# A change to a kernel

A Trainium2 kernel in Tile. Each change is traced through the code before it is run; then its result is given, and at the end why.

## The inputs

From the reference program:

~~~python
D_MODEL = 1024
BATCH = 1
SEQ = 256
DEPTH = 2
CHUNK = 64
Q_BLOCK = 128
N_MEM = 256
EPS = 1e-6
F32 = jnp.float32
GLA_HEADS = 4
GLA_DK = 32
GLA_DV = 64
GLA_GATE_RANK = 16
GLA_GATE_TAU = 16.0
GLA_QK = GLA_HEADS * GLA_DK
GLA_V = GLA_HEADS * GLA_DV
S5_GROUPS = 16
S5_GROUP_CH = 16
S5_STATE = 64
S5_WIDTH = S5_GROUPS * S5_GROUP_CH
S5_DT_MIN = 1e-3
S5_DT_MAX = 1e-1
FOX_HEADS = 8
FOX_DH = 64
FOX_W = FOX_HEADS * FOX_DH
XA_HEADS = 4
XA_DH = D_MODEL // XA_HEADS
D_FF = 2816
N_BRANCH = 3
IN_SIZES = (GLA_QK, GLA_QK, GLA_V, GLA_V, GLA_GATE_RANK, S5_WIDTH, FOX_W, FOX_W, FOX_W, FOX_HEADS, N_BRANCH * D_MODEL)
D_IN = GLA_QK + GLA_QK + GLA_V + GLA_V + GLA_GATE_RANK + S5_WIDTH + 3 * FOX_W + FOX_HEADS + N_BRANCH * D_MODEL
kernel_name = 'hybrid_gla_s5_fox_macaron_sandwich'
~~~

The reference program's inputs, by name, type and shape:

~~~text
x: float32 [1, 256, 1024]
mem: float32 [1, 256, 1024]
ffn1_pre_g: float32 [2, 1024]
ffn1_w_gu: float32 [2, 1024, 5632]
ffn1_w_down: float32 [2, 2816, 1024]
ffn1_post_g: float32 [2, 1024]
mix_pre_g: float32 [2, 1024]
w_in: float32 [2, 1024, 5656]
gla_gate_w: float32 [2, 16, 128]
gla_gate_b: float32 [2, 128]
gla_norm_g: float32 [2, 256]
w_gla_up: float32 [2, 256, 1024]
s5_a_re: float32 [2, 16, 64]
s5_a_im: float32 [2, 16, 64]
s5_log_dt: float32 [2, 16]
s5_b_re: float32 [2, 16, 64, 16]
s5_b_im: float32 [2, 16, 64, 16]
s5_c_re: float32 [2, 16, 16, 64]
s5_c_im: float32 [2, 16, 16, 64]
s5_d: float32 [2, 256]
s5_glu_w: float32 [2, 256, 256]
s5_glu_b: float32 [2, 256]
w_s5_up: float32 [2, 256, 1024]
fox_f_b: float32 [2, 8]
w_fox_up: float32 [2, 512, 1024]
w_mix_out: float32 [2, 1024, 1024]
mix_post_g: float32 [2, 1024]
xa_pre_g: float32 [2, 1024]
xa_mem_g: float32 [2, 1024]
xa_w_q: float32 [2, 1024, 1024]
xa_w_kv: float32 [2, 1024, 2048]
xa_w_o: float32 [2, 1024, 1024]
xa_post_g: float32 [2, 1024]
ffn2_pre_g: float32 [2, 1024]
ffn2_w_gu: float32 [2, 1024, 5632]
ffn2_w_down: float32 [2, 2816, 1024]
ffn2_post_g: float32 [2, 1024]
~~~

## The kernel

This version passes the check below. Parts that the changes do not touch are left out, as marked.

~~~python
import math
from contextlib import ExitStack
import concourse.bass as bass
import concourse.tile as tile
from concourse import mybir
from concourse._compat import with_exitstack
F32 = mybir.dt.float32
F32R = mybir.dt.float32r
BF16 = mybir.dt.bfloat16
I32 = mybir.dt.int32
AF = mybir.ActivationFunctionType
ALU = mybir.AluOpType
AX = mybir.AxisListType
PSUM = bass.MemoryType.PSUM
L, D, SEQ, NMEM, DFF = 2, 1024, 256, 256, 2816
KT = D // 128
NFT = DFF // 128
EPS = 1e-6
NEG = -3.0e38
TWO_PI_A = 6.28125
TWO_PI_B = float.fromhex("0x1.fb4p-10")
TWO_PI_C = 2.0 * math.pi - TWO_PI_A - TWO_PI_B
ROUND = 12582912.0
E_F32 = 2.7182817459106445
E_REL = math.log(math.e / E_F32)
PI_IN = 3.1415925
WB = 7
WF = 5
HALF = 1024
WARM = 6
TAIL = 5
C_ID, C_FM, C_P2, C_HM, C_E4, C_END = 0, 128, 512, 520, 524, 556
PASSES = ((0, 0), (0, 1), (1, 0))
def full(t):
    return t if isinstance(t, bass.AP) else t[:]
def halves(ap):
    return [ap[:, n * 512:(n + 1) * 512] for n in range(2)]
def two(ap):
    return full(ap).rearrange("p (a b) -> p a b", a=2)
class Trunk:
    def __init__(self, ctx, tc, a):
        self.tc, self.nc, self.a = tc, tc.nc, a
        nc = self.nc
        self.per = ctx.enter_context(tc.tile_pool(name="per", bufs=1))
        self.wp = ctx.enter_context(tc.tile_pool(name="wp", bufs=WB, reuse_waits="tile"))
        self.mm = ctx.enter_context(tc.tile_pool(name="mm", bufs=4, space=PSUM))
        self.pa = ctx.enter_context(tc.tile_pool(name="pa", bufs=1, space=PSUM))
        self.dr = ctx.enter_context(tc.tile_pool(name="dr", bufs=2, space=bass.MemoryType.DRAM))
        self.tasks, self.credit, self.eager = [], 0.0, False
        per = self.per
        self.x = per.tile([128, 2, D], F32, name="x")
        self.cst = per.tile([128, C_END], F32, name="cst")
        self.mhalf = per.tile([128, 8], F32, name="mhalf")
        self.ebase = per.tile([128, 8], F32, name="ebase")
        self.er = per.tile([128, 8, 64], F32, name="er")
        self.ei = per.tile([128, 8, 64], F32, name="ei")
        self.rho = per.tile([128, 8, 64], F32, name="rho")
        self.col = per.tile([128, 40], F32, name="col")
        self.ident = self.cst[:, C_ID:C_ID + 128]
# ... lines 60 to 64 left out
        def add(ap, n=2048):
            for c in range(0, n, HALF):
                self.plan.append(ap[:, c:min(c + HALF, n)])
        def ffn(l, i):
            gu, dn = a[f"ffn{i}_gu"], a[f"ffn{i}_dn"]
            q = 0
            for j in range(NFT):
                add(gu[l, j])
                if j >= 4 and j % 2 == 0:
                    n = min(q + 2, NFT - TAIL)
                    for k in range(q, n):
                        add(dn[l, k], D)
                    q = n
            for k in range(q, NFT):
                add(dn[l, k], D)
            self.parts.append(len(self.plan))
# ... lines 81 to 89 left out
            def gate(b, c):
                add(a["w_cols"][l, 6 + 4 * b + c])
            def up(b, c):
                if b == 2:
                    add(a["w_fup"][l, c], 1024)
                else:
                    add(a["w_up"][l, b, c], 512)
# ... lines 97 to 119 left out
    def house(self, homes):
        at = self.parts.pop(0)
        for n, home in enumerate(homes):
            self.homes[at - len(homes) + n] = home
    def room(self, lag=0):
        return self.n_split < len(self.plan) and (self.n_split in self.homes or self.n_ring < WB - lag)
    def fetch(self, upto):
        while self.n_dma < min(upto, len(self.plan)):
            src = self.plan[self.n_dma]
            wf = self.wp.tile([128, HALF], F32, tag="wf", name="wf", bufs=WF)
            n = src.shape[1]
            self.nc.sync.dma_start(wf[:, 0:n], src)
            self.raw[self.n_dma] = (wf, n)
            self.n_dma += 1
    def split_next(self, eng=None, defer=False):
# ... lines 135 to 142 left out
        else:
            self.n_ring += 1
            h = self.wp.tile([128, HALF], F32R, tag="wh", name="wh")
            lo = self.wp.tile([128, HALF], F32R, tag="wl", name="wl")
# ... lines 147 to 151 left out
    def ahead(self, lag=1):
        while self.room(lag):
            self.split_next()
    def take(self):
        while self.n_split <= self.n_take:
            self.split_next()
        self.n_take += 1
        return self.ready.pop(self.n_take - 1)
    def free(self, n=1):
        for _ in range(n):
            self.n_ring -= self.n_free not in self.homes
            self.n_free += 1
    def start(self, gen, first=False):
        t = [gen, 0]
        self.tasks.insert(0 if first else len(self.tasks), t)
        return t
    def run_tasks(self, share=1.0):
        self.credit += share
        if self.credit < 1.0:
            return
        self.credit -= 1.0
        for t in list(self.tasks):
            t[1] -= 1
            if t[1] <= 0:
                try:
                    t[1] = next(t[0]) or 1
                except StopIteration:
                    self.tasks.remove(t)
    def finish(self, t):
        if t in self.tasks:
            for _ in t[0]:
                pass
            self.tasks.remove(t)
    def tick(self):
        if not self.eager:
            self.ahead()
        self.rest()
    def rest(self, share=1.0):
        self.run_tasks(share)
        if self.eager:
            self.ahead()
    def split(self, h, lo, src, eng=None, vector=False, defer=False):
        h = full(h)
        if vector:
            self.nc.vector.tensor_copy(h, src)
        else:
            self.nc.scalar.copy(h, src)
        def low():
            (eng or self.nc.vector).tensor_tensor(full(lo), src, h.bitcast(F32), op=ALU.subtract)
        if defer:
            return low
        low()
    def split_ps(self, h, lo, ps):
        h, src = full(h), full(ps)
        if len(h.shape) == 3:
            src = src.rearrange("p (a b) -> p a b", a=h.shape[1])
        self.split(h, lo, src)
    def mm3(self, out, lhs, rhs, start, stop):
        for n, (i, j) in enumerate(PASSES):
            self.nc.tensor.matmul(out, lhsT=lhs[i], rhs=rhs[j], start=start and n == 0, stop=stop and n == 2)
    def gain(self, src):
        g = self.per.tile([128, D], F32, tag="gain", name="gain", bufs=2)
        self.nc.sync.dma_start(g, src.partition_broadcast(128))
        return g
    def gains(self, *names):
        yield 4
        self.gp, *gn = [self.gain(src) for src in names]
        self.gn = gn[0] if gn else None
    def bank(self):
        return self.mm.tile([128, 512], F32, tag="mm", name="mm")
    def pbank(self, i):
        return self.pa.tile([128, 512], F32, tag=f"pa{i}", name="pa")
    def xt(self):
        h = self.per.tile([128, KT, 256], F32R, tag="xth", name="xth")
        lo = self.per.tile([128, KT, 256], F32R, tag="xtl", name="xtl")
        return h, lo
    def proj_cols(self, xt):
        xh, xl = xt
        ps = self.bank()
# ... lines 231 to 245 left out
        xh, xl = xt
        ps = [self.bank(), self.bank()]
# ... lines 248 to 262 left out
        ps = [self.bank(), self.bank()]
# ... lines 264 to 284 left out
    def acc_banks(self):
        return [[self.pbank(2 * t + n) for n in range(2)] for t in range(2)]
    def rows(self, banks, w, lhs, k, nk, t, ns=(0, 1)):
        tk = slice(t * 128, (t + 1) * 128)
        for n in ns:
            c = slice(n * 512, (n + 1) * 512)
            self.mm3(banks[t][n], (lhs[0][:, tk], lhs[1][:, tk]), (w[0][:, c], w[1][:, c]), k == 0, k == nk - 1)
    def rows_step(self, banks, lhs, k0, nk):
        for i in range(len(lhs)):
            w = self.take()
            for t in range(2):
                self.rows(banks, w, lhs[i], k0 + i, nk, t)
            self.free()
            self.tick()
    def tail(self, banks, lhs, k0, nk):
        n_last = nk - k0
        w = [self.take() for _ in range(n_last)]
        def go(t, *hooks):
            for n in range(2):
                for i in range(n_last):
                    for c, hook in hooks:
                        if c == n_last * n + i:
                            hook()
                    self.rows(banks, w[i], lhs[i], k0 + i, nk, t, (n,))
        return go, n_last
    def work(self):
        return self.per.tile([128, D], F32, tag="nw", name="nw", bufs=2)
    def sumsq(self, src, n, f=1.0):
        s = self.per.tile([128, 1], F32, tag=f"ss{n}", name="ss", bufs=4)
        jk = self.per.tile([128, 512], BF16, tag="junk", name="junk")
        self.nc.scalar.activation(jk, src, AF.Square, scale=math.sqrt(f / D), accum_out=s)
        return s
    def rstd(self, ss, eps):
        v = self.per.tile([128, 1], F32, tag="rv", name="rv", bufs=2)
        r = self.per.tile([128, 1], F32, tag="rr", name="rr", bufs=2)
        self.nc.vector.tensor_scalar(v, ss[0], ss[1], eps, op0=ALU.add, op1=ALU.add)
        self.nc.gpsimd.tensor_tensor(r, v, self.mhalf[:, 0:1], op=ALU.pow)
        return r
# ... lines 323 to 325 left out
        def square(n):
            ss.append(self.sumsq(banks[n], n, f))
        def times(n):
            self.nc.vector.tensor_tensor(halves(yg)[n], banks[n], halves(g)[n], op=ALU.mult)
        def second():
            square(1)
            r = self.rstd(ss, f * EPS)
            times(1)
            return yg, r
        return square, times, second
    def post2(self, t, yg, r):
        for o, xx in zip(halves(yg), halves(self.x[:, t])):
            self.nc.vector.scalar_tensor_tensor(xx, o, r, xx, op0=ALU.mult, op1=ALU.add)
    def pre1(self, src, g):
        i, gg = halves(src), halves(g)
        r = self.rstd([self.sumsq(x, n) for n, x in enumerate(i)], EPS)
        return i, gg, r
    def pre2(self, x, g, r):
        hn = self.work()
        for o, i, gg in zip(halves(hn), x, g):
            self.nc.vector.scalar_tensor_tensor(o, i, r, gg, op0=ALU.mult, op1=ALU.mult)
        return hn
    def turn(self, hn, q):
        ps = self.bank()
        for i in range(4):
            k = q * 4 + i
            self.nc.tensor.transpose(ps[:, i * 128:(i + 1) * 128], hn[:, k * 128:(k + 1) * 128], self.ident)
        return ps
    def pre3(self, t, q, ps, xt, vector=False):
        s = (slice(None), slice(q * 4, q * 4 + 4), slice(t * 128, (t + 1) * 128))
        self.split(xt[0][s], xt[1][s], ps[:].rearrange("p (a b) -> p a b", a=4), vector=vector)
    def turned(self, t, hn, xt):
        for q, ps in enumerate([self.turn(hn, q) for q in range(2)]):
            self.pre3(t, q, ps, xt)
    def boundary(self, banks, tail, half, width=None, fill=None):
        nc = self.nc
        go_tail, last = tail
        gpost, gpre = self.gp, self.gn
        self.ahead(0)
        go_tail(0)
        square, times, second = self.post1(banks[0], gpost, half)
        square(0)
        times(0)
        y0 = second()
        xt = self.xt()
        st = {}
        def turn(t, q):
            self.pre3(t, q, self.turn(st[t], q), xt)
        def early():
            self.post2(0, *y0)
            h0 = self.pre1(self.x[:, 0], gpre)
            st["p1"] = self.post1(banks[1], gpost, half)
            st["p1"][0](0)
            st[0] = self.pre2(*h0)
            st["p1"][1](0)
            turn(0, 0)
        self.free(last)
        go_tail(1, (2 * last - 1, early))
        p = self.turn(st[0], 1)
        y1 = st["p1"][2]()
        self.pre3(0, 1, p, xt)
        def late():
            self.post2(1, *y1)
            st[1] = self.pre2(*self.pre1(self.x[:, 1], gpre))
        if fill is not None:
            late()
            fill(0)
            fill(1)
            self.turned(1, st[1], xt)
            return xt, None
        ps, go = self.head(width)
        late()
        go(0, xt, (46, lambda: turn(1, 0)))
        turn(1, 1)
        go(1, xt)
        self.free(4)
        self.ahead()
        return xt, ps
    def store(self, banks, tail):
        nc, out = self.nc, self.a["out"]
        for t in range(2):
            tail[0](t)
            square, times, second = self.post1(banks[t], self.gp, True)
            square(0)
            times(0)
            y, r = second()
            for n, (o, xx) in enumerate(zip(halves(y), halves(self.x[:, t]))):
                nc.vector.scalar_tensor_tensor(xx, o, r, xx, op0=ALU.mult, op1=ALU.add)
                nc.sync.dma_start(out[t * 128:(t + 1) * 128, n * 512:(n + 1) * 512], xx)
    def first(self, g, width):
        V = self.nc.vector
        xt = self.xt()
        hn = [self.work() for _ in range(2)]
        r = [None, None]
        def factor(t):
            x = halves(self.x[:, t])
            ss = [self.sumsq(x[0], 0)]
            if t == 0:
                ss.append(self.per.tile([128, 1], F32, tag="ss1", name="ss", bufs=4))
                jk = halves(hn[1])[1]
                V.scalar_tensor_tensor(jk, x[1], 1.0 / D, x[1], op0=ALU.mult, op1=ALU.mult, accum_out=ss[1])
            else:
                ss.append(self.sumsq(x[1], 1))
            r[t] = self.rstd(ss, EPS)
        def times(t, n):
            V.scalar_tensor_tensor(halves(hn[t])[n], halves(self.x[:, t])[n], r[t], g[n], op0=ALU.mult, op1=ALU.mult)
# ... lines 432 to 445 left out
        def early():
            self.pre3(1, 0, self.turn(hn[1], 0), xt)
            times(1, 1)
# ... lines 449 to 454 left out
    def ffn(self, xt, ps, pool, extra=None):
        nc = self.nc
        hs = [None] * NFT
        def two_halves():
            t = pool.tile([128, 2, HALF], F32R, tag="e0", name="we")
            return t[:, 0], t[:, 1]
        self.house((two_halves, lambda: [pool.tile([128, HALF], F32R, tag=n, name="we") for n in ("e1", "e2")]))
        def split_h(j, src):
            hh = pool.tile([128, 256], F32R, tag="hh", name="hh", bufs=6)
            hl = pool.tile([128, 256], F32R, tag="hl", name="hl", bufs=6)
            self.split(hh, hl, src)
            hs[j] = (hh, hl)
        def act(gate, up, n):
            sil = pool.tile([128, n], F32, tag=f"sil{n}", name="sil", bufs=2)
            nc.scalar.activation(sil, gate, AF.Silu)
            h = pool.tile([128, n], F32, tag=f"h{n}", name="h", bufs=2)
            nc.vector.tensor_tensor(h, sil, up, op=ALU.mult)
            return h
        def first_tiles():
            for j, p in enumerate(ps):
                h = [act(p[:, t * 256:t * 256 + 128], p[:, t * 256 + 128:t * 256 + 256], 128) for t in range(2)]
                yield 2
                pt = self.bank()
                for t in range(2):
                    nc.tensor.transpose(pt[:, t * 128:(t + 1) * 128], h[t], self.ident)
                split_h(j, pt[:, 0:256])
        self.start(first_tiles())
        acc = None
        q = 0
        for j in range(2, NFT):
            p = self.proj_cols(xt)
            split_h(j, act(p[:, 0:256], p[:, 256:512], 256))
            self.run_tasks()
            if extra is not None and j == 3:
                self.start(extra())
            if j >= 4 and j % 2 == 0:
                if acc is None:
                    acc = self.acc_banks()
                n = min(2 * q + 2, NFT - TAIL)
                self.rows_step(acc, hs[2 * q:n], 2 * q, NFT)
                q += 1
        return acc, self.tail(acc, hs[n:], n, NFT)
    def s5_setup(self, l, pool):
        nc, a = self.nc, self.a
        V, G, S, T = nc.vector, nc.gpsimd, nc.scalar, nc.tensor
        col = self.col
        nc.sync.dma_start(col, a["cols"][l])
        ct = pool.tile([128, 2, 8, 32], F32, tag="ct", name="ct")
        nc.sync.dma_start(ct, a["s5_ct"][l])
        bt = pool.tile([128, 2, 8, 32], F32, tag="bt", name="bt")
        nc.sync.dma_start(bt, a["s5_bt"][l])
        n = [0]
        def t8(*shape):
            n[0] += 1
            return pool.tile([128] + list(shape or (8,)), F32, tag=f"s{n[0]}", name=f"s{n[0]}")
        def tt(o, x, y, op, eng=V):
            eng.tensor_tensor(o, x, y, op=op)
            return o
        def exp1(x):
            e, c = t8(), t8()
            G.tensor_tensor(e, self.ebase, x, op=ALU.pow)
            V.tensor_scalar(c, x, E_REL, 1.0, op0=ALU.mult, op1=ALU.add)
            return e, c
# ... lines 518 to 540 left out
        S.activation(sh, r, AF.Sin, scale=0.5)
# ... lines 542 to 585 left out
        def times(x, k, m):
            return x.unsqueeze(2).to_broadcast([128, 8, m, 32]), k.rearrange("p k j -> p j k").unsqueeze(
                3).to_broadcast([128, 8, m, 32])
        wa = pool.tile([128, 2, 8, 4, 32], F32, tag="e0", name="wa")
        w1, w2 = [pool.tile([128, 8, 4, 32], F32, tag=n, name=n) for n in ("e1", "e2")]
# ... lines 591 to 598 left out
        m2 = self.m2 = self.per.tile([128, 2, 8, 128], F32, tag="m2", name="m2")
        m3 = self.m3 = self.per.tile([128, 2, 8, 4, 32], F32, tag="m3", name="m3")
        m1 = self.m1 = self.per.tile([128, 8, 4, 32], F32, tag="m1", name="m1")
# ... lines 602 to 614 left out
        ps = self.bank()
# ... lines 616 to 620 left out
        hk = pool.tile([128, 2, 4, 32], F32, tag="hk", name="hk")
        V.transpose(hk[:].rearrange("p q k h -> p (q k h)"), ps[:, 0:256])
        yield
        dd = pool.tile([128, 2, 32], F32, tag="dd", name="dd")
# ... lines 625 to 627 left out
        for s in range(4):
            for r in range(4):
                S.copy(m1[32 * s:32 * s + 32, r:r + 5:4, 0:4 - s], hk[32 * r:32 * r + 32, :, s:4])
            yield
        er, ei = self.er, self.ei
        V.memset(er[:, :, 0:1], 1.0)
        V.memset(ei[:, :, 0:1], 0.0)
        for k in range(6):
            m = 1 << k
            cb = cs[:, k + 2, :].unsqueeze(2).to_broadcast([128, 8, m])
            sb = sn[:, k + 2, :].unsqueeze(2).to_broadcast([128, 8, m])
            lo, hi = slice(0, m), slice(m, 2 * m)
            y1, y2 = u1[:, :, lo], u2[:, :, lo]
            tt(y1, er[:, :, lo], cb, ALU.mult)
# ... lines 642 to 648 left out
    def gla_gates(self, l, psm, com, pool):
        nc, a, col = self.nc, self.a, self.col
        V, S = nc.vector, nc.scalar
        def tl(shape, name):
            return pool.tile(shape, F32, tag=name, name=name)
        z, gd = self.gz, tl([128, 256], "dg")[0:16]
        S.copy(gd, psm[0:16, 0:256])
        S.activation(z[32:40, 256:512], psm[32:40, 0:256], AF.Identity, bias=col[32:40, 5:6])
        yield
        pz = self.pbank(0)
        nc.tensor.matmul(pz[:, 0:256], lhsT=self.gw, rhs=gd, start=True, stop=True)
        S.activation(z[:, 0:256], pz[:, 0:256], AF.Identity, bias=col[:, 4:5])
        zz = self.per.tile([128, D], F32, tag="gain", name="zz", bufs=2)
        ze, zu, zl = zz[:, 0:512], zz[:, 512:1024], tl([128, 512], "zl")
        self.zeu = ze, zu
        S.activation(ze, z, AF.Abs)
        S.activation(ze, ze, AF.Exp, scale=-1.0)
        V.tensor_scalar(z, z, 0.0, None, op0=ALU.min)
        yield
        V.tensor_scalar(zu, ze, 1.0, None, op0=ALU.add)
        S.activation(zl, zu, AF.Ln)
        V.scalar_tensor_tensor(zu, zu, -1.0, ze, op0=ALU.add, op1=ALU.subtract)
        yield
        V.tensor_tensor(z, z, zl, op=ALU.subtract)
        V.tensor_tensor(z, z, zu, op=ALU.add)
# ... lines 674 to 676 left out
        self.fc = com.tile([128, 256], F32, tag="fc", name="fc")
        V.tensor_tensor_scan(self.fc[32:40], self.scan0[32:40, 1:2].to_broadcast([8, 256]), z[32:40, 256:512], 0.0,
                             op0=ALU.mult, op1=ALU.add)
        eg, ieg, dg = tl([128, 256], "eg"), tl([128, 256], "ieg"), tl([128, 256], "dg")
        S.activation(eg, g, AF.Exp, scale=1.0 / 16.0)
        S.activation(ieg, g, AF.Exp, scale=-1.0 / 16.0)
        g3 = g[:].rearrange("p (c i) -> p c i", c=4)
        V.tensor_tensor(dg[:].rearrange("p (c i) -> p c i", c=4), g3[:, :, 63:64].to_broadcast([128, 4, 64]), g3,
                        op=ALU.subtract)
        S.activation(dg, dg, AF.Exp, scale=1.0 / 16.0)
        self.ge = (eg, ieg, dg)
    def gla(self, l, psm, vg, sgg, com, pool):
# ... lines 689 to 691 left out
        nc, ident = self.nc, self.ident
        V, S, G, T = nc.vector, nc.scalar, nc.gpsimd, nc.tensor
        eg, ieg, kd = self.ge
        def tl(shape, name):
            return pool.tile(shape, F32, tag=name, name=name)
        hm = self.cst[:, C_HM:C_HM + 4]
        kie, keg, ae = tl([128, 256], "g"), self.zeu[0][:, 0:256], tl([128, 3], "ae")
        V.tensor_tensor(kd, ks, kd, op=ALU.mult)
        V.tensor_tensor(kie, ks, ieg, op=ALU.mult)
        V.tensor_tensor(keg, ks, eg, op=ALU.mult)
# ... lines 702 to 710 left out
        for e in (eg, ieg):
            V.tensor_tensor(e, qs, e, op=ALU.mult)
            qb.append(self.per.tile([128, 4, 256], F32, tag="nw", name="qb", bufs=2))
# ... lines 714 to 763 left out
        V.tensor_reduce(ov, o8, axis=AX.X, op=ALU.add)
# ... lines 765 to 776 left out
        goh = com.tile([128, 2, 256], F32R, tag="goh", name="goh")
        gol = com.tile([128, 2, 256], F32R, tag="gol", name="gol")
        self.split_ps(goh, gol, pot)
        self.gla_out = (goh, gol, 2)
    def s5(self, l, com):
        nc, u4 = self.nc, self.u4
        V, S, T = nc.vector, nc.scalar, nc.tensor
        m1, m2, m3 = self.m1, self.m2, self.m3
        er, ei, rho = (x[:].rearrange("p j c -> p (j c)") for x in (self.er, self.ei, self.rho))
        def tt(o, x, y, op):
            V.tensor_tensor(o, x, y, op=op)
# ... lines 788 to 792 left out
        z = self.per.tile([128, 2, 512], F32, tag="gain", name="z5", bufs=2)
        w = com.tile([128, 512], F32, tag="w5", name="w5")
# ... lines 795 to 801 left out
        py = self.pbank(2)
# ... lines 803 to 808 left out
        xs = self.per.tile([128, 2, 8, 64], F32, tag="m2", name="xs")
# ... lines 810 to 830 left out
        V.tensor_scalar(y2, y2, 0.044715, 1.0, op0=ALU.mult, op1=ALU.add)
        tt(y2, y2, py, ALU.mult)
        S.activation(w, y2, AF.Tanh, scale=math.sqrt(2.0 / math.pi))
        yield
        V.scalar_tensor_tensor(yu, w, 1.0, py, op0=ALU.add, op1=ALU.mult)
        yv = com.tile([128, 4, 2, 64], F32, tag="suh", name="yv")
        yd = self.dr.tile([128, 512], F32, tag="yd", name="yd")
# ... lines 838 to 856 left out
        soh = com.tile([128, 2, 256], F32R, tag="sul", name="soh")
        sol = com.tile([128, 2, 256], F32R, tag="suh", name="sol")
# ... lines 859 to 864 left out
    def fox_tiles(self, q, pool):
        nc, a = self.nc, self.a
        fq = pool.tile([128, 4, 256], F32, tag="fq", name="fq")
        fk = pool.tile([128, 4, 256], F32, tag="fk", name="fk")
        nc.sync.dma_start(fq[64:128], a["onehot"][0:64, 4 * q:4 * q + 4])
        nc.sync.dma_start(fk[64:128], a["onehot"][64:128, 4 * q:4 * q + 4])
        return fq, fk
    def fox_proj(self, fqk, xt):
        S, V = self.nc.scalar, self.nc.vector
        fcb = self.fc[32:40].unsqueeze(1).to_broadcast([8, 4, 256])
        for dst, sc in zip(fqk, (-0.125, 1.0)):
            ps = two(self.proj_cols(xt))
            for hh in range(2):
                S.activation(dst[0:64, hh:hh + 3:2], ps[64 * hh:64 * hh + 64], AF.Copy, scale=sc)
            if sc == 1.0:
                V.tensor_copy(dst[64:72], fcb)
            else:
                V.tensor_scalar(dst[96:104], fcb, -1.0, None, op0=ALU.mult)
            self.rest()
    def fox(self, q, fqk, fv, out, pool):
        nc = self.nc
        V, S, T = nc.vector, nc.scalar, nc.tensor
        fq, fk = fqk
        spans = ((0, slice(0, 128)), (1, slice(128, 384)))
        lms, pts = {}, {}
        def tl(shape, name):
            return pool.tile(shape, F32, tag=name, name=name, bufs=2)
        def logits(i):
            lg = self.pbank(0)
            T.matmul(lg[:, 0:128], lhsT=fq[:, i, 0:128], rhs=fk[:, i, 0:128], start=True, stop=True)
            T.matmul(lg[:, 128:384], lhsT=fq[:, i, 128:256], rhs=fk[:, i], start=True, stop=True)
            lm, nm, sm = tl([128, 512], "lm")[:, 0:384], tl([128, 2], "nm"), tl([128, 2], "sm")
            for b, c in spans:
                V.tensor_tensor_reduce(lm[:, c], self.fmask[:, c], lg[:, c], scale=1.0, scalar=3e38, op0=ALU.add, op1=ALU.min, accum_out=nm[:, b:b + 1])
                S.activation(lm[:, c], lm[:, c], AF.Exp, scale=-1.0, bias=nm[:, b:b + 1], accum_out=sm[:, b:b + 1])
            lms[i] = (lm, sm)
        def scale(i):
            lm, sm = lms[i]
            V.reciprocal(sm, sm)
            for b, c in spans:
                V.tensor_scalar(lm[:, c], lm[:, c], sm[:, b:b + 1], None, op0=ALU.mult)
        def turn(i):
            lm, _ = lms.pop(i)
            pt = self.pbank(1)
            for n in range(3):
                T.transpose(pt[:, n * 128:(n + 1) * 128], lm[:, n * 128:(n + 1) * 128], self.ident)
            pts[i] = tl([128, 512], "ptn")[:, 0:384]
            S.copy(pts[i], pt[:, 0:384])
        def values(i):
            pf = self.bank()
            ps = [pts.pop(i), pts.pop(i + 1)]
            for n in range(2):
                for h, p in enumerate(ps):
                    c = slice((4 * q + i + h) * 64, (4 * q + i + h) * 64 + 64)
                    o = pf[64 * h:64 * h + 64]
                    T.matmul(o[:, 128 * n:256], lhsT=fv[:, n, c], rhs=p[:, 256:384] if n else p[:, 0:256],
                             start=n == 0, stop=n == 1)
            hp = (4 * q + i) // 2
            self.split_ps(out[0][:, hp], out[1][:, hp], pf[:, 0:256])
# ... lines 924 to 934 left out
    def s5_load(self, l, psu, com):
        nc, a = self.nc, self.a
        su = com.tile([128, 4, 2, 64], F32, tag="suh", name="su")
        for q in range(2):
            nc.scalar.copy(su[:, :, q], psu[:, q * 256:(q + 1) * 256].rearrange("p (c s) -> p s c", s=4))
        self.u4 = com.tile([128, 8, 64], F32, tag="sul", name="u4")
        ud = self.dr.tile([128, 512], F32, tag="ud", name="ud")
        nc.sync.dma_start(ud, su[:].rearrange("p s q c -> p (s q c)"))
        ud = ud[:].rearrange("(r g) (s n) -> s g r n", r=4, s=4)
        for s in range(4):
            nc.sync.dma_start(self.u4[32 * s:32 * s + 32].rearrange("g (r q) c -> g r (q c)", r=4), ud[s])
        self.glw = com.tile([128, 2, 256], F32, tag="glw", name="glw")
        nc.sync.dma_start(self.glw, a["s5_glu"][l])
        self.hb = com.tile([128, 2], F32, tag="hb", name="hb")
        nc.vector.tensor_scalar(self.hb, self.col[:, 2:4], 0.5, None, op0=ALU.mult)
    def mixer(self, l, xt, pvr, com):
        tc, nc = self.tc, self.nc
        V, S, G = nc.vector, nc.scalar, nc.gpsimd
        fox = tuple(com.tile([128, 4, 256], F32R, tag=n, name=n) for n in ("foh", "fol"))
        fx = self.fox_tiles(0, com)
        with tc.tile_pool(name=f"gla_{l}", bufs=1, reuse_waits="tile") as gp:
            self.scan0 = gp.tile([128, 256], F32, tag="scan0", name="scan0")
            nc.sync.dma_start(self.scan0, self.a["scan0"].partition_broadcast(128))
            self.gmask = gp.tile([128, 256], I32, tag="gmask", name="gmask")
            nc.sync.dma_start(self.gmask, self.a["gmask"])
            self.gz = gp.tile([128, 512], F32, tag="z", name="z")
            V.memset(self.gz[:, 256:512], 0.0)
            vg = gp.tile([128, 2, 256], F32, tag="vg", name="vg")
            sgg = gp.tile([128, 2, 256], F32, tag="sgg", name="sgg")
            xh, xl = xt
            wh, wl = self.take()
            psm = self.bank()
            for k in range(KT):
                w = slice(k * 64, (k + 1) * 64)
                self.mm3(psm[0:64, 0:256], (wh[:, w], wl[:, w]), (xh[:, k, :], xl[:, k, :]), k == 0, k == KT - 1)
            self.free()
            gla = self.start(self.gla(l, psm, vg, sgg, com, gp))
            self.run_tasks()
            self.ahead()
            for t in range(2):
                S.copy(vg[:, t], pvr[t][:, 0:256])
                sg = gp.tile([128, 256], F32, tag="g", name="sg")
                S.activation(sg, pvr[t][:, 256:512], AF.Tanh, scale=0.5)
                V.scalar_tensor_tensor(sgg[:, t], sg, 1.0, pvr[t][:, 256:512], op0=ALU.add, op1=ALU.mult)
            self.eager = True
            pqk = self.proj_cols(xt)
            qs = gp.tile([128, 256], F32, tag="qs", name="qs")
            ks = gp.tile([128, 256], F32, tag="ks", name="ks")
            S.activation(qs, pqk[:, 0:256], AF.Copy, scale=32.0 ** -0.5)
            S.copy(ks, pqk[:, 256:512])
            self.qk = qs, ks
            self.rest()
# ... lines 987 to 991 left out
            fv = com.tile([128, 2, 512], F32, tag="fv", name="fv")
            pv = self.proj_rows(xt)
            for t in range(2):
                S.copy(fv[:, t], pv[t])
            self.rest()
            f0 = self.start(self.fox(0, fx, fv, fox, com), True)
            gts = [self.gates(xt, com) for _ in range(2)]
            self.finish(gla)
        late = tc.tile_pool(name=f"late_{l}", bufs=1, reuse_waits="tile")
        lp = late.__enter__()
        acc = lp.tile([128, 4, 512], F32, tag="acc", name="acc")
# ... lines 1003 to 1022 left out
    def gates(self, xt, pool):
        ps = self.proj_cols(xt)
        gt = pool.tile([128, 512], F32, tag="gt", name="gt", bufs=2)
        self.nc.scalar.activation(gt, ps, AF.Tanh, scale=0.5)
        self.rest()
        return gt
    def up(self, branch, ahead=True):
        oh, ol, nk = branch
        w = self.take()
# ... lines 1032 to 1041 left out
    def merge2(self, b, c0, gts, branch, acc):
        V = self.nc.vector
        for c, gt in zip((c0, c0 + 1), gts):
            pu = self.up(branch)
            if b == 0:
                V.scalar_tensor_tensor(acc[:, c], gt, 1.0, pu, op0=ALU.add, op1=ALU.mult)
            else:
                V.scalar_tensor_tensor(gt, gt, 1.0, pu, op0=ALU.add, op1=ALU.mult)
                self.nc.gpsimd.tensor_tensor(acc[:, c], acc[:, c], gt, op=ALU.add)
            self.run_tasks(branch[2] / 4)
    def merge_last(self, gts, branch, acc):
        V, S = self.nc.vector, self.nc.scalar
        mt = self.xt()
        prev = None
        for c in range(5):
            if c < 4:
# ... lines 1058 to 1062 left out
            if c:
                sl = slice(2 * c - 2, 2 * c)
                V.scalar_tensor_tensor(mt[1][:, sl], two(acc[:, c - 1]), 0.5, mt[0][:, sl].bitcast(F32),
                                       op0=ALU.mult, op1=ALU.subtract)
            if c < 4:
                V.tensor_tensor(acc[:, c], acc[:, c], gt, op=ALU.add)
                self.nc.scalar.activation(mt[0][:, 2 * c:2 * c + 2], two(acc[:, c]), AF.Copy, scale=0.5)
        return mt
    def xa_mem(self, l, com):
        ms = [com.tile([128, D], F32, tag=n, name="mem") for n in ("fq", "fk")]
        for t in range(2):
            self.nc.sync.dma_start(ms[t], self.a["mem"][t * 128:(t + 1) * 128])
        gm = com.tile([128, D], F32, tag="fv", name="gm")
        self.nc.sync.dma_start(gm, self.a["xa_mem_g"][l].partition_broadcast(128))
        yield 6
        self.mem = ms
        for m in ms:
            r = self.rstd([self.sumsq(x, n) for n, x in enumerate(halves(m))], EPS)
            yield
            for x, g in zip(halves(m), halves(gm)):
                self.nc.vector.scalar_tensor_tensor(x, x, r, g, op0=ALU.mult, op1=ALU.mult)
            yield
    def xa_mem_t(self, mt):
        for t in range(2):
            self.turned(t, self.mem[t], mt)
            yield
    def xa_softmax(self, h, qt, kt, pts, com, pool):
        V, S, T = self.nc.vector, self.nc.scalar, self.nc.tensor
        yield
        lg = self.pbank(h % 2)
        for t in range(2):
            for k in range(2):
                tk = slice(t * 128, (t + 1) * 128)
                self.mm3(lg[:, t * 256:(t + 1) * 256], [q[:, k, tk] for q in qt],
                         [kk[h // 2][:, 2 * (h % 2) + k] for kk in kt], k == 0, k == 1)
        nm = pool.tile([128, 2], F32, tag="nm", name="nm", bufs=2)
        sm = pool.tile([128, 2], F32, tag="sm", name="sm", bufs=2)
        V.tensor_reduce(nm, two(lg), axis=AX.X, op=ALU.max, negate=True)
        p = com.tile([128, 512], F32, tag="gt", name="p", bufs=2)
        for t in range(2):
            c = slice(t * 256, (t + 1) * 256)
            S.activation(p[:, c], lg[:, c], AF.Exp, bias=nm[:, t:t + 1], accum_out=sm[:, t:t + 1])
        yield
        V.reciprocal(sm, sm)
        for t in range(2):
            c = slice(t * 256, (t + 1) * 256)
            V.tensor_scalar(p[:, c], p[:, c], sm[:, t:t + 1], None, op0=ALU.mult)
        yield
        pp = self.pbank(2 + h % 2)
        for m in range(2):
            for t in range(2):
                T.transpose(pp[:, m * 256 + t * 128:m * 256 + t * 128 + 128],
                            p[:, t * 256 + m * 128:t * 256 + m * 128 + 128], self.ident)
        tags = (("lm", 2), ("ptn", 2)) if h < 2 else ((("suh", 1), ("sul", 1)), (("m1", 1), ("glw", 1)))[h - 2]
        pts[h] = [(self.per if n == "m1" else com).tile([128, 2, 256], F32R, tag=n, name="pt", bufs=b) for n, b in tags]
        self.split_ps(*pts[h], pp)
    def xa_value(self, h, v, pt, ot):
        po = self.bank()
        for i in range(2):
            e = slice(h * 256 + i * 128, h * 256 + i * 128 + 128)
            for m in range(2):
                self.mm3(po[:, i * 256:(i + 1) * 256], [x[m][h // 2][:, e.start % 512:e.start % 512 + 128] for x in v],
                         [x[:, m] for x in pt], m == 0, m == 1)
        self.split_ps(ot[0][:, 2 * h:2 * h + 2], ot[1][:, 2 * h:2 * h + 2], po)
    def xa(self, xt, mt, kt, com, lp, pool):
        S, V = self.nc.scalar, self.nc.vector
# ... lines 1129 to 1132 left out
        self.house([lambda ns=ns: [com.tile([128, HALF], F32R, tag=n, name="we") for n in ns]
                    for ns in (("foh", "fol"), ("fq", "fk"))])
        for h in range(4):
            qt = [com.tile([128, 2, 256], F32R, tag=n, name="qT") for n in ("goh", "gol")]
# ... lines 1137 to 1141 left out
        vh = lp.tile([128, 2, D], F32R, tag="acc", name="v")
        vl = com.tile([128, 2, 512], F32R, tag="fv", name="v")
        vl = [[vl[:, t], lp.tile([128, 512], F32R, tag="gt", name="v", bufs=2)] for t in range(2)]
# ... lines 1145 to 1164 left out
    def xa_values(self, hs, v, pts, ot):
        for h in hs:
            self.xa_value(h, v, pts[h], ot)
            yield
    def xa_key(self, q, mt, kt):
        c = slice(2 * (q % 2), 2 * (q % 2) + 2)
        self.split_ps(*[k[q // 2][:, c] for k in kt], self.proj_cols(mt))
    def run(self, depth=L):
# ... lines 1173 to 1176 left out
        zero = zero.rearrange("p a b -> p (a b)").bitcast(BF16)
        warm = self.bank()
        ones = self.ei[0:1, 0:2].rearrange("p a b -> p (a b)")
        nc.vector.memset(ones, 1.0)
        row = self.per.tile([128, D], F32, tag="gain", name="gain", bufs=2)[0:1]
        nc.sync.dma_start(row, a["ffn1_pre_g"][0:1])
        gn = [self.pbank(2), self.pbank(3)]
        for i in range(WARM):
            nc.tensor.matmul(warm, lhsT=zero[:, 0:128], rhs=zero, start=i == 0, stop=i == WARM - 1)
            if i == 3:
                for p, rr in zip(gn, halves(row)):
                    nc.tensor.matmul(p, lhsT=ones, rhs=rr, start=True, stop=True)
        for xx, src in zip(halves(self.x[:, 0]), halves(a["x"][:, 0])):
            nc.sync.dma_start(xx, src)
        nc.sync.dma_start(self.ident, a["cst"][:, C_ID:C_ID + 128])
        self.fetch(2)
        nc.sync.dma_start(self.x[:, 1], a["x"][:, 1])
        nc.vector.memset(self.mhalf, -0.5)
        nc.vector.memset(self.ebase, E_F32)
        self.fetch(WF)
        nc.sync.dma_start(self.cst[:, C_ID + 128:], a["cst"][:, C_ID + 128:])
        xt, ps = self.first(gn, 256)
        for l in range(depth):
            self.start(self.gains(a["ffn1_post_g"][l], a["mix_pre_g"][l]))
            self.gw = self.per.tile([16, 128], F32, tag="gw", name="gw")
            nc.sync.dma_start(self.gw, a["gla_gate_w"][l])
            with tc.tile_pool(name=f"f1_{l}", bufs=1, reuse_waits="tile") as pool:
                acc, tail = self.ffn(xt, ps, pool, lambda: self.s5_setup(l, pool))
                xt, ps = self.boundary(acc, tail, True, width=512)
            with tc.tile_pool(name=f"mx_{l}", bufs=1, reuse_waits="tile") as com:
                late, lp, acc, gts = self.mixer(l, xt, ps, com)
                with tc.tile_pool(name=f"xa_{l}", bufs=1, reuse_waits="tile") as pool:
                    mt = tuple(self.per.tile([128, KT, 256], F32R, tag=n, name="mt") for n in ("m2", "m3"))
                    xt = self.merge_last(gts, self.s5_out, acc)
                    mem = self.start(self.xa_mem_t(mt))
                    banks = self.acc_banks()
                    pairs = [(xt[0][:, k], xt[1][:, k]) for k in range(KT)]
                    def mix_home():
                        t = lp.tile([128, 2, HALF], F32R, tag="acc", name="we")
                        return t[:, 0], t[:, 1]
                    self.house((mix_home, lambda: [p.tile([128, HALF], F32R, tag=n, name="we")
                                                   for p, n in ((self.per, "m1"), (com, "fv"))]))
                    for k in range(0, KT - TAIL, 2):
                        self.rows_step(banks, pairs[k:min(k + 2, KT - TAIL)], k, KT)
                    self.finish(mem)
                    tail = self.tail(banks, pairs[KT - TAIL:], KT - TAIL, KT)
                    kt = [[com.tile([128, 4, 256], F32R, tag=n, name="kT") for n in ns] for ns in (("foh", "fol"), ("fq", "fk"))]
                    xt, _ = self.boundary(banks, tail, False, fill=lambda q: self.xa_key(q, mt, kt))
                    self.start(self.gains(a["xa_post_g"][l], a["ffn2_pre_g"][l]))
                    banks, tail = self.xa(xt, mt, kt, com, lp, pool)
                    xt, ps = self.boundary(banks, tail, False, width=256)
                late.__exit__(None, None, None)
            end = l + 1 == depth
            self.start(self.gains(a["ffn2_post_g"][l], *([] if end else [a["ffn1_pre_g"][l + 1]])))
            with tc.tile_pool(name=f"f2_{l}", bufs=1, reuse_waits="tile") as pool:
                acc, tail = self.ffn(xt, ps, pool)
                if end:
                    self.store(acc, tail)
                else:
                    xt, ps = self.boundary(acc, tail, True, width=256)
@with_exitstack
def trunk_kernel(ctx: ExitStack, tc: tile.TileContext, aps):
    trunk = Trunk(ctx, tc, aps)
    with tc.manual_schedule():
        trunk.run()
def _layout(inp):
# ... lines 1243 to 1245 left out
    def cols(w):
        n = w.shape[2] // 128
        k = w.shape[1] // 128
        return w.reshape(L, k, 128, n, 128).transpose(0, 3, 2, 1, 4)
    def chunks(w):
        n = w.shape[2] // 256
        return np.ascontiguousarray(w.reshape(L, KT, 128, n, 256).transpose(0, 3, 2, 1, 4)).reshape(L, n, 128, 2048)
    def rows(w):
        return np.ascontiguousarray(
            w.reshape(L, -1, 2, 128, w.shape[2]).transpose(0, 1, 3, 2, 4)).reshape(L, -1, 128, 2 * w.shape[2])
    def rows4(w):
        return np.ascontiguousarray(
            w.reshape(L, -1, 4, 128, w.shape[2]).transpose(0, 1, 3, 2, 4)).reshape(L, -1, 128, 4 * w.shape[2])
    o["x"] = np.ascontiguousarray(f["x"].reshape(2, 128, D).transpose(1, 0, 2))
    o["mem"] = np.ascontiguousarray(f["mem"].reshape(NMEM, D))
    for i in (1, 2):
        gu = f[f"ffn{i}_w_gu"].reshape(L, KT, 128, 2, NFT, 128).transpose(0, 4, 2, 1, 3, 5)
        o[f"ffn{i}_gu"] = np.ascontiguousarray(gu).reshape(L, NFT, 128, 2048)
        o[f"ffn{i}_dn"] = f[f"ffn{i}_w_down"].reshape(L, NFT, 128, D)
    w = f["w_in"]
    sizes = [("gq", 128), ("gk", 128), ("gv", 256), ("gr", 256), ("gd", 16), ("su", 256), ("fq", 512), ("fk", 512),
             ("fv", 512), ("ff", 8), ("gates", 3072)]
    p, at = {}, 0
    for name, n in sizes:
        p[name] = w[:, :, at:at + n]
        at += n
    o["w_cols"] = chunks(np.concatenate([p[n] for n in ("gq", "gk", "su", "fq", "fk", "gates")], axis=2))
    small = np.zeros((L, D, 64), np.float32)
    small[:, :, 0:16] = p["gd"]
    small[:, :, 32:40] = p["ff"]
    o["w_small"] = np.ascontiguousarray(small.reshape(L, KT, 128, 64).transpose(0, 2, 1, 3)).reshape(L, 128, 512)
    o["w_gvr"] = rows4(np.concatenate([p["gv"], p["gr"]], axis=2))
    o["w_fv"] = rows4(p["fv"])
    gu_, su_, fu_ = f["w_gla_up"], f["w_s5_up"], f["w_fox_up"]
    o["w_up"] = np.stack([np.ascontiguousarray(
        cols(x).reshape(L, 4, 2, 128, 2, 128).transpose(0, 1, 3, 2, 4, 5)).reshape(L, 4, 128, 512)
        for x in (gu_, su_)], axis=1)
    o["w_fup"] = np.ascontiguousarray(
        cols(fu_).reshape(L, 4, 2, 128, 4, 128).transpose(0, 1, 3, 2, 4, 5)).reshape(L, 4, 128, 1024)
    o["w_mix"] = rows(f["w_mix_out"])
    o["xa_q"] = chunks(f["xa_w_q"])
    o["xa_k"] = chunks(f["xa_w_kv"][:, :, :D])
    o["xa_v"] = np.concatenate([rows4(f["xa_w_kv"][:, :, D + n * 512:D + (n + 1) * 512]) for n in range(2)], axis=1)
    o["xa_o"] = rows(f["xa_w_o"])
    for n in ("ffn1_pre_g", "ffn1_post_g", "mix_pre_g", "mix_post_g", "xa_pre_g", "xa_mem_g", "xa_post_g",
              "ffn2_pre_g", "ffn2_post_g", "gla_norm_g", "gla_gate_w"):
        o[n] = np.ascontiguousarray(f[n])
    pair = [4 * (j % 2) + j // 2 for j in range(8)]
    col = np.zeros((L, 128, 40), np.float32)
    col[:, :, 32:34] = f["s5_d"].reshape(L, 8, 32)[:, pair].reshape(L, 2, 128).transpose(0, 2, 1)
    col[:, :, 2:4] = f["s5_glu_b"].reshape(L, 2, 128).transpose(0, 2, 1)
    col[:, :, 4] = f["gla_gate_b"]
    col[:, 32:40, 5] = f["fox_f_b"]
    col[:, :, 8:16] = f["s5_a_re"].reshape(L, 8, 128)[:, pair].transpose(0, 2, 1)
    col[:, :, 16:24] = f["s5_a_im"].reshape(L, 8, 128)[:, pair].transpose(0, 2, 1)
    col[:, :, 24:32] = np.repeat(f["s5_log_dt"].reshape(L, 8, 2)[:, pair], 64, axis=2).transpose(0, 2, 1)
    o["cols"] = col
    bt = np.zeros((L, 2, 64, 2, 8, 2, 16), np.float32)
    ct = np.zeros((L, 2, 64, 2, 8, 2, 16), np.float32)
    for i, (b, c) in enumerate((("s5_b_re", "s5_c_re"), ("s5_b_im", "s5_c_im"))):
        bb = f[b].reshape(L, 8, 2, 64, 16)[:, pair]
        cc = f[c].reshape(L, 8, 2, 16, 64)[:, pair]
        for g in range(2):
            bt[:, g, :, i, :, g, :] = bb[:, :, g].transpose(0, 2, 1, 3)
            ct[:, g, :, i, :, g, :] = cc[:, :, g].transpose(0, 3, 1, 2)
    o["s5_bt"] = bt.reshape(L, 128, 2, 8, 32)
    o["s5_ct"] = ct.reshape(L, 128, 2, 8, 32)
    o["s5_glu"] = np.ascontiguousarray(f["s5_glu_w"].reshape(L, 2, 128, 256).transpose(0, 2, 1, 3))
    cst = np.zeros((128, C_END), np.float32)
    r = np.arange(128)
    cst[:, C_ID:C_ID + 128] = np.eye(128)
    for c in (0, 256):
        cst[:, C_FM + c:C_FM + c + 128] = np.where(r[:, None] >= r[None, :], 0.0, -NEG)
    o["scan0"] = (np.arange(256) % 64 != 0).astype(np.float32)
    cst[:, C_P2:C_P2 + 8] = (2.0 ** np.arange(8))[None, :]
    cst[:, C_E4:C_E4 + 32] = r[:, None] % 32 == np.arange(32)[None, :]
    cst[:, C_HM:C_HM + 4] = r[:, None] // 32 == np.arange(4)[None, :]
    o["cst"] = cst
    o["gmask"] = np.ascontiguousarray(
        np.tile((np.arange(64)[None, :] >= (r % 64)[:, None]).astype(np.int32), (1, 4)))
# ... lines 1326 to 1331 left out
def kernel(**inputs):
# ... lines 1333 to 1339 left out
    for name, a in _layout(inputs).items():
        arrays[f"in_{name}"] = a
        aps[name] = nc.dram_tensor(f"in_{name}", a.shape, _mybir.dt.from_np(a.dtype), kind="ExternalInput").ap()
    aps["out"] = nc.dram_tensor("out_x", (SEQ, D), F32, kind="ExternalOutput").ap()
# ... lines 1344 to 1348 left out
~~~

## The check

Each version is built for the chip and then run in the instruction-level simulator with its race detector on. The run must end, and the outputs must be finite and agree with the reference within bounds. A version can fail by a data race, a semaphore race, a deadlock, NaN or inf, wrong values, a read of memory that it has not written, or a refusal by the build. The simulator fills memory that was never written with NaN and refuses most reads of bytes that still belong to an earlier tile. Tile gives a tile its slot at its first write; tiles of one tag take their slots in the order in which the code first writes them, while other ready work may be reordered; a deadlock over slots is found when the kernel is built.

## Change 1, to the kernel above

~~~diff
--- before.py
+++ after.py
@@ -652,8 +652,11 @@
         def tl(shape, name):
             return pool.tile(shape, F32, tag=name, name=name)
         z, gd = self.gz, tl([128, 256], "dg")[0:16]
-        S.copy(gd, psm[0:16, 0:256])
-        S.activation(z[32:40, 256:512], psm[32:40, 0:256], AF.Identity, bias=col[32:40, 5:6])
+        S.copy(gd, psm[64:80, 0:256])
+        S.copy(z[32:40, 256:512], psm[96:104, 0:256])
+        V.tensor_tensor(gd, gd, psm[0:16, 0:256], op=ALU.add)
+        V.scalar_tensor_tensor(z[32:40, 256:512], psm[32:40, 0:256], col[32:40, 5:6], z[32:40, 256:512],
+                               op0=ALU.add, op1=ALU.add)
         yield
         pz = self.pbank(0)
         nc.tensor.matmul(pz[:, 0:256], lhsT=self.gw, rhs=gd, start=True, stop=True)
@@ -961,12 +964,13 @@
             V.memset(self.gz[:, 256:512], 0.0)
             vg = gp.tile([128, 2, 256], F32, tag="vg", name="vg")
             sgg = gp.tile([128, 2, 256], F32, tag="sgg", name="sgg")
-            xh, xl = xt
             wh, wl = self.take()
             psm = self.bank()
-            for k in range(KT):
-                w = slice(k * 64, (k + 1) * 64)
-                self.mm3(psm[0:64, 0:256], (wh[:, w], wl[:, w]), (xh[:, k, :], xl[:, k, :]), k == 0, k == KT - 1)
+            for k in range(0, KT, 2):
+                for n, (i, j) in enumerate(PASSES):
+                    for o in range(2):
+                        nc.tensor.matmul(psm[0:64, 0:256], lhsT=(wh, wl)[i][:, (k + o) * 64:(k + o + 1) * 64],
+                                         rhs=xt[j][:, k + o, :], start=k == 0 and n == 0 and o == 0, stop=k == KT - 2 and n == 2 and o == 1)
             self.free()
             gla = self.start(self.gla(l, psm, vg, sgg, com, gp))
             self.run_tasks()
~~~

### Trace

1. The hunks, in order.
- Hunk 1, `gla_gates`: `S.copy(gd, psm[0:16, 0:256])` becomes `S.copy(gd, psm[64:80, 0:256])`. The Identity activation with bias becomes `S.copy(z[32:40, 256:512], psm[96:104, 0:256])`. Two vector instructions are added that add `psm[0:16]` into `gd`, and `psm[32:40]` plus `col[32:40, 5:6]` into `z[32:40, 256:512]`. Buffers: PSUM tile `psm` (tag `mm`), `gd` (tag `dg`), `self.gz` (tag `z`), `col`.
- Hunk 2, `mixer`: `xh, xl = xt` is removed. The loop over `k` calling `self.mm3` becomes a loop over `k` in steps of 2, over `PASSES`, over `o`, with one matmul into `psm[0:64, 0:256]`.

2. The matmul loop by hand. `KT` is 1024 // 128 = 8, so `k` is 0, 2, 4, 6. For each there are 3 passes and 2 values of `o`, which makes 4·3·2 = 24 matmuls, the same as 8·3 before.
- First trip, `k=0, n=0, (i,j)=(0,0), o=0`: lhsT is `wh[:, 0:64]`, rhs is `xt[0][:, 0, :]`, start is True, stop False.
- Next, `o=1`: `wh[:, 64:128]`, `xt[0][:, 1, :]`, start False.
- Middle, `k=4, n=1, (0,1), o=1`: `wh[:, 320:384]` with `xt[1][:, 5, :]`.
- Last, `k=6, n=2, (1,0), o=1`: `wl[:, 448:512]`, `xt[0][:, 7, :]`, stop True since `KT - 2` is 6.
Every (k, pass) product appears exactly once. `w_small` is 512 wide, so the slice end of 512 fits.

3. Is the removed name `xh, xl` used later in `mixer`? The printed later uses are `self.proj_cols(xt)`, `self.proj_rows(xt)` and `self.gates(xt, com)`, all with `xt`. Lines 987 to 991 and 1003 to 1022 are left out, and nothing is presumed about them. `xt` itself is a tuple of two tiles, from `return h, lo` in `xt()`, so `xt[j][:, k + o, :]` has shape [128, 256] like the old `xh[:, k, :]`.

4. Which partitions of `psm` do these matmuls write? The output AP is `psm[0:64, 0:256]` for both `o=0` and `o=1`. The output partitions do not depend on `o`. The stationary operand has 64 columns, so M is 64 and two quadrants, 0-31 and 32-63, receive data. Question: does any instruction write `psm[64:128]`?

The Trainium skill, on the TensorEngine, says that for column tiling the output's start partition is the column tile. Here the start is always 0. No matmul lands at partition 64. On PSUM the skill has a first matmul clear bits over the quadrants written, rounded up to a multiple of 32; with M = 64 the rounding adds nothing, and data outside the output is not touched anyway.

5. Other candidate writers of `psm[64:104]`. `psm = self.bank()` is a fresh tile of shape [128, 512] from pool `mm`, with its slot given at its first write, which is the matmul. Between `self.bank()` and `self.gla(l, psm, ...)` the printed lines hold only the matmul loop and `self.free()`. `self.take()` is before it and may call `split_next`, whose omitted lines have no `psm` handle in their arguments. `gla` begins with three lines left out (689 to 691), one of which evidently drives `gla_gates`; `psm` goes there as an argument. `gla_gates` reads it in its very first statements, before any yield, with the printed body intact from `def` onwards. Nothing printed writes `psm[64:80]` or `psm[96:104]`.

6. The read itself. `S.copy(gd, psm[64:80, 0:256])` reads 16 partitions starting at 64, columns 0 to 255. The tile is allocated at 128 partitions, so the read is in bounds of the tile. Those bytes have not been written under this tile. The bank slot was held by earlier tiles of tag `mm`: `bufs=4`, and `mm` banks were used by `warm`, `turn`, `proj_cols` and the first two-bank `head` call. Those tiles wrote all 128 partitions in many cases, for example `turn` transposes into `ps[:, ...]`.

So the bytes hold either the never-written fill or data belonging to an earlier tile. The check states that the simulator refuses most reads of bytes that still belong to an earlier tile, and fills never-written memory with NaN. By the time layer 0 reaches `mixer`, many `bank()` calls have cycled the 4 slots: `ffn` alone calls `proj_cols` for j from 2 to 21, each with a bank. Old tile data is therefore what sits there, and a refused read follows.

7. Could the sum still be right if the read were allowed? The final value would be `psm[64:80] + psm[0:16]`. The matmuls already sum both parities into `psm[0:16]`, so the correct value is `psm[0:16]` alone and the stale half would be an unrelated addition. Values would also be wrong, but that comes after the read.

8. Legality of the new instructions. `V.tensor_tensor(gd, gd, psm[0:16, 0:256])` has one SBUF and one PSUM input, so at most one tensor input is from PSUM, as the skill requires of the vector engine. `gd` starts at partition 0 and the PSUM operand at 0. `V.scalar_tensor_tensor` takes `psm[32:40]`, a [8, 1] scalar `col[32:40, 5:6]`, and `z[32:40, 256:512]`; starts are all 32, outputs are SBUF float32, and in-place equal patterns have no shifted overlap. `S.copy` from partition 64 to 0 and from 96 to 32 crosses partitions at quadrant starts, of the same kind as the existing `S.copy(m1[32 * s:...], hk[32 * r:...])`. The shapes 16 by 256 and 8 by 256 match. No refusal arises from operand form.

9. Ordering. `gd` is written by scalar and then read by vector; `z` is memset by vector, overwritten by scalar in the 8 rows, and updated by vector. Tile tracks these through tile accesses, and the two engines on the bank of `psm` are ordered by its bank-level dependencies. `xt` and weight tiles are read before `self.free()` as before. PSUM accumulation has a single `start` at the first matmul, and the single group covers one bank, so no second clear cuts the sum.

10. Slots. No tile is added, and `dg`, `z`, `mm` counts are unchanged, so no new deadlock is found.

11. Weighing. Only one fault is certain on every schedule: the first statement of `gla_gates` reads `psm[64:80, 0:256]`, while the only writes to that tile go to `psm[0:64, 0:256]`. The code reads as a two-column-group split whose matmul output was left at partition 0 for both parities. The read should be met as stale or unwritten bytes, before the wrong sums of step 7 could be compared. If the memory check let it through, NaN or wrong values would be the next outcome. The forecast is a refused read in layer 0's mixer.

Verdict before the run: it reads memory that it has not written, or goes out of bounds (chance of passing: 2 in 100).

### Result

The version read memory that it had not written, or went out of bounds.

~~~text
RuntimeError: Attempt to read data for psum tensor mm_2536 (id: 47) accessed memory that's potentially conflicting with
  - mm_2440 (line 221, id: 45)
~~~

## Trying a fix

Steps 4 to 6 found it: `mm_2536` (id 47) is likely `psm`, and `mm_2440` (line 221, id 45) the earlier `mm` tile whose bytes remain in `psm[64:80]`. A repair can send the `o=1` products to `psm[64:128]`, with a start and stop of their own.

~~~diff
--- before.py
+++ after.py
@@ -970,6 +970,6 @@
                 for n, (i, j) in enumerate(PASSES):
                     for o in range(2):
-                        nc.tensor.matmul(psm[0:64, 0:256], lhsT=(wh, wl)[i][:, (k + o) * 64:(k + o + 1) * 64],
-                                         rhs=xt[j][:, k + o, :], start=k == 0 and n == 0 and o == 0, stop=k == KT - 2 and n == 2 and o == 1)
+                        nc.tensor.matmul(psm[64 * o:64 * o + 64, 0:256], lhsT=(wh, wl)[i][:, (k + o) * 64:(k + o + 1) * 64],
+                                         rhs=xt[j][:, k + o, :], start=k == 0 and n == 0, stop=k == KT - 2 and n == 2)
             self.free()
             gla = self.start(self.gla(l, psm, vg, sgg, com, gp))
~~~

Each parity gets 12 products in its own two quadrants, so all four read ranges are written and each sum is cleared once. The first matmul of `o=1` clears only quadrants 64-127 and spares the open `o=0` sum. The two halves are added in `gla_gates`. The remaining risks are a left-out use of `xh` or `xl`, and the interleaved groups in one bank; `fox` already writes output at partition 64, so both look small. Chance of passing: 92 in 100.

The patched version was refused by the build.

~~~text
DOES NOT COMPILE: (Matmult: I-2538)Source Kernel "kernel:"File "kernel.py",line 972 [INTERNAL_ERROR] [NCC_IXCG864] ISA check failed
 6# 0x000056376CFD359B in bin/walrus_driver
[cut]
~~~

### A second try, on top of the first

The run shows that the first cause was right, but its patch fell short: it moved the `o=1` output to a place that these operands cannot use. The message, cut at its end, names Matmult I-2538 at line 972, the patched matmul, as failing the ISA check. That is likely the first `o=1` product, the earliest to start at partition 64. `wh`, `wl` and both tiles of `xt` are `F32R`, and the Trainium skill's page on PSUM says that float32r matmuls force col_grp=0xf, all four column groups, which does not fit a 64-column tile at partition 64. `fox` does write `pf[64 * h:64 * h + 64]`, yet from `F32` operands. A repair can keep the two column tiles and present both operands as `F32`. The bits stay valid, since `split` already subtracts `h.bitcast(F32)`.

~~~diff
--- before.py
+++ after.py
@@ -970,6 +970,7 @@
                 for n, (i, j) in enumerate(PASSES):
                     for o in range(2):
-                        nc.tensor.matmul(psm[64 * o:64 * o + 64, 0:256], lhsT=(wh, wl)[i][:, (k + o) * 64:(k + o + 1) * 64],
-                                         rhs=xt[j][:, k + o, :], start=k == 0 and n == 0, stop=k == KT - 2 and n == 2)
+                        nc.tensor.matmul(psm[64 * o:64 * o + 64, 0:256],
+                                         lhsT=(wh, wl)[i][:, (k + o) * 64:(k + o + 1) * 64].bitcast(F32),
+                                         rhs=xt[j][:, k + o, :].bitcast(F32), start=k == 0 and n == 0, stop=k == KT - 2 and n == 2)
             self.free()
             gla = self.start(self.gla(l, psm, vg, sgg, com, gp))
~~~

All 24 products now have the operand dtype, the 64-column width and the output start that `fox` already builds with, so the ISA check should pass. Slicing before `bitcast(F32)` follows `mt[0][:, sl].bitcast(F32)`, and no tile or slot is added. Remaining risks are the two sums open at once in one bank, though in separate quadrants, and a left-out use of `xh` or `xl`; the build reached code generation, which speaks against the latter. Chance of passing: 88 in 100.

The patched version passed the check.

The run confirms that two column tiles with `F32` operands build and pass; the patched version was not run on a chip. The second try's sentence that the run before it showed the first cause to be right goes too far: that build was refused before any read was simulated. The message of change 1 and this pass bear that cause out. It cures the read fault and keeps the change's split and additions. It gives up `F32R` operands for all 24 products, although those with `o=0` start at partition 0; a bitcast of the `o=1` products alone was not tested. No other printed place needs mending.

## Why change 1 failed

The deciding rule, that most reads of bytes still owned by an earlier tile are refused, comes from the stated check and the message. Before the change the reads of `psm[0:16]` and `psm[32:40]` stayed inside `psm[0:64]`, which the matmuls wrote.

The runs showed a second rule, hidden while every product of this loop started at partition 0. Float32r matmuls use all four column groups, says the PSUM page, so a 64-column product that starts at partition 64 cannot take that dtype. The refusal names no such rule; that the same matmuls build once their operands are read as `F32` bears out that the dtype decides, while the column groups as the reason are inferred.

A chip would be harmed too by change 1 as written (not run). The PSUM page says unwritten bytes keep their old data readable by ScalarE, so leftovers would be added to sums already complete in partitions 0 to 63.

The trace in hindsight. The cause was found: step 4 decided it by showing that the output partitions do not depend on `o`, and step 6 carried it to the refused read.

Step 11 is false: "Only one fault is certain on every schedule: the first statement". Two reads are certain, `psm[64:80]` and `psm[96:104]`; step 5 had listed both. Step 7's wrong sum is also certain if the reads were allowed. Step 11's reading of the change as a two-column-group split is borne out by the patched version, where the same additions join two real halves. No step looked at whether `F32R` operands can feed such a split.

Step 5's "evidently drives" rests on left-out lines of `gla`, and step 6's "two-bank `head` call" on the left-out `head`. Step 5 also calls the printed body of `gla_gates` intact "from `def` onwards", but lines 674 to 676 are left out; they come after the reads and do not bear on them. The result bears out step 6's conclusion, which step 11's "stale or unwritten" had reopened: the bytes belonged to an earlier tile, not to never-written memory.

To carry over. When a change makes a consumer read a second partition group of a PSUM tile, check that some matmul's output slice covers that group; a loop variable that moves only the operands leaves the group holding an earlier tile's data. Then check that the operands' dtype allows that slice's start: the build refused float32r for a 64-column product, and the start at partition 64 was the new part.
